# A change to a kernel

A Trainium2 kernel in raw Bass. Each change is traced through the code before it is run; then its result is given, and at the end why.

## The inputs

From the reference program:

~~~python
D_MODEL = 1024
BATCH = 1
SEQ = 256
DEPTH = 1
HEAD_DIM = 64
RWKV_HEADS = 6
RWKV_W = RWKV_HEADS * HEAD_DIM
D_DECAY_LORA = 64
D_AAA_LORA = 64
D_GATE_LORA = 128
RWKV_SPLITS = (RWKV_W, RWKV_W, RWKV_W, D_DECAY_LORA, D_AAA_LORA, D_GATE_LORA)
RWKV_COLS = sum(RWKV_SPLITS)
GN_EPS = 64e-5
NSA_Q_HEADS = 6
NSA_KV_GROUPS = 2
NSA_Q_PER_KV = NSA_Q_HEADS // NSA_KV_GROUPS
NSA_W = NSA_Q_HEADS * HEAD_DIM
NSA_KV_W = NSA_KV_GROUPS * HEAD_DIM
NSA_N_BRANCH = 3
NSA_SPLITS = (NSA_W,) + (NSA_KV_W,) * 6 + (NSA_Q_HEADS * NSA_N_BRANCH,)
NSA_COLS = sum(NSA_SPLITS)
CMP_LEN = 32
CMP_STRIDE = 16
CMP_HIDDEN = 128
SEL_LEN = 64
SEL_TOPK = 16
WINDOW = 512
Q_BLOCK = 64
FORCED_BONUS = 1e3
NEG_INF = -1e30
S5_GROUPS = 16
S5_CH = 16
S5_W = S5_GROUPS * S5_CH
S5_STATE = 64
DT_MIN = 0.001
DT_MAX = 0.1
D_MIX = RWKV_W + NSA_W + S5_W
N_IN = RWKV_COLS + NSA_COLS + S5_W
D_FF = 2816
CONV_W = 3
PLE_DIM = 256
NORM_EPS = 1e-6
DEPTH_2 = 2
N_POOL_LAYERS = DEPTH_2 // 2
ATTN_BLOCK = 128
def setup_inputs(seed=0):
    out = dict(first_inputs(seed))
    for name, value in second_inputs(seed + 1).items():
        if name != "x":
            out[name + "_2"] = value
    return out
def setup_inputs(seed=0):
    import zlib
    import numpy as np
    out = dict(_drawn_inputs(seed))
    spreads = {}
    factors = {'post_mix_norm': 3.738,
     'pre_ffn_norm': 3.498,
     'post_ffn_norm': 4.765,
     'rw_k_k': 7.73,
     'rw_k_a': 4.228,
     'rw_gn_w': 4.828,
     'rw_gn_b': 4.522,
     'cmp_pe_k': 64.0,
     'cmp_pe_v': 8.0,
     's5_lam_re': 64.0,
     's5_lam_im': 25.6,
     's5_log_dt': 26.544,
     's5_b_re': 36.896,
     's5_b_im': 35.752,
     's5_c_re': 36.808,
     's5_c_im': 36.28,
     'conv_b': 3.578,
     'ple_norm': 8.0,
     'ada_b_2': 3.27,
     'norm1_g_2': 7.089,
     'norm2_g_2': 4.892,
     'pool_scale_2': 3.654,
     'kv_norm_g_2': 8.0,
     'kv_ada_b_2': 8.0,
     'ffn_conv_b_2': 8.0}
    for name, (base, spread) in spreads.items():
        noise = np.random.default_rng([zlib.crc32(name.encode()), seed]).standard_normal(out[name].shape)
        drawn = base * np.exp(spread * noise) if base else spread * noise
        out[name] = __import__('jax').numpy.asarray(drawn.astype(out[name].dtype))
    for name, factor in factors.items():
        out[name] = (out[name] * factor).astype(out[name].dtype)
    return out
~~~

## The kernel

This version passes the check below. Parts that the changes do not touch are left out, as marked.

~~~python
import itertools
import math
from contextlib import ExitStack
import concourse.bass as bass
from concourse import mybir
F32 = mybir.dt.float32
F32R = mybir.dt.float32r
ALU = mybir.AluOpType
ACT = mybir.ActivationFunctionType
AX = mybir.AxisListType
P = 128
T = 256
D = 1024
KT = D // P
FF = 2816
FT = FF // P
HD = 64
BANKS = 8
SLOTS = 6
SLOT = 2048
# ... lines 21 to 50 left out
    def settle(self):
        for signal, value in self.open.values():
            self.eng.wait_ge(signal, value)
        self.open = {}
def two_block_kernel(nc, a, out):
    ctx = ExitStack()
    with ctx:
        sems = {}
        def sem(name):
            if name not in sems:
                sems[name] = ctx.enter_context(nc.semaphore(name))
            return sems[name]
# ... lines 63 to 102 left out
        HN, ARENA0, ARENA = SLOTS * SLOT, SLOTS * SLOT + 2 * KT * T, 27520
        def place(name, off, dtype, *dims):
            with ExitStack() as brief:
                if off:
                    brief.enter_context(nc.sbuf_tensor(name + "_offset", [P, off], F32))
                flat = brief.enter_context(nc.sbuf_tensor(name, [P, math.prod(dims)], dtype))
            return shaped(flat, *dims)
# ... lines 110 to 117 stand in the diff
            n = math.prod(dims)
            assert off + n <= ARENA, (off, dims)
            flat = arena[:, off:off + n]
            return flat if len(dims) == 1 else shaped(flat, *dims)
        def parts(name, off, *dims):
            assert off + math.prod(dims) <= ARENA
            return place(name, ARENA0 + off, F32R, *dims)
# ... lines 125 to 169 left out
        TM = [[at(M0 + 768 * i, 2, 3, P) for i in range(6)] + [at(M0 + 15360 + 768 * i, 2, 3, P) for i in range(3)],
              [at(o, 2, 3, P) for o in (2816, 3584, 4352, 5664, 6432, M0 + 17664, M0 + 18432)] +
              [place("hn_a", HN, F32, 2, 3, P), place("hn_b", HN + KT * T, F32, 2, 3, P)]]
# ... lines 173 to 175 left out
        AM = [at(M0 + 10752, 3, 2, P), place("am_1", HN + KT * T, F32, 3, 2, P)]
        AU = [at(M0 + 11520, 3, 2, P), at(1536, 3, 2, P)]
        EB, HB = at(M0, 4, 3, P), at(M0 + 1536, 4, 3, P)
        ST = at(2816, 7, 3, P)
        Pend = at(5632, 3, 8)
        assert M0 + 17664 <= ARENA
# ... lines 182 to 188 stand in the diff
        assert 13312 + FT * T <= HI0
        ct = at(5632, 2, 2, T)
        eT = at(8192, KT, T)
        eb, sqb, yb = at(6656, KT, T), at(8704, KT, T), at(10752, KT, T)
        pu = at(10240, KT, T)
# ... lines 194 to 201 left out
        hn2_lo, hn2_hi = parts("hn2_lo", 14400, KT, T), parts("hn2_hi", 16448, KT, T)
# ... lines 203 to 252 left out
        def mc(layer, which, i):
            j = 48 * layer + 8 * which + i
            return mod[:, j:j + 1]
        def kmaj(w, c0, c1, k0=0, k1=KT):
            return w.rearrange("(k p) n -> p k n", p=P)[:, k0:k1, c0:c1]
# ... lines 258 to 292 left out
        for f in range(3):
            for i in range(11):
                for x, nm in enumerate(("ug", "uu")):
                    chunk_src[nm, f, i] = k256(ffn_up[f], 11 * x + i)
                    split.add((nm, f, i))
            for m in range(4):
                for i in range(3):
                    chunk_src["down", f, m, i] = k256(ffn_down[f], m, 8 * i, min(8 * i + 8, FT))
# ... lines 301 to 333 left out
        def given_back(job):
# ... lines 335 to 344 left out
            if job[0] == "ug" and job[1] == 0:
                return sem("act_split"), job[2] + 1
            if job[0] == "uu" and job[1] > 0:
                return sem("act_split"), FT * job[1] + job[2] + 1
            if job[0] == "pg":
                return sem("h_ready"), 2 * KT + job[1] + 1
            if job[0] == "pp":
                return sem("x_split"), KT * 5 + job[1] + 1
# ... lines 353 to 358 stand in the diff
        for name, src in vecs:
            r, n, k = row0[name], src.shape[0], 0
            while k < n:
                m = min(n - k, P - (r + k) % P)
                pieces.append((r + k, m, src[k:k + m, :]))
# ... lines 364 to 372 left out
        conv_base = [0, 2 * FT, 3 * FT]
# ... lines 374 to 384 left out
        def _(pe):
# ... lines 386 to 408 left out
            def opened(job):
                bank = next_bank()
                numbered(job, bank)
                return banks[:, bank, :]
# ... lines 413 to 427 left out
            def chunk(key):
                if key not in begun:
                    in_turn(key)
                    begun.add(key)
                    if key == early[0]:
                        pe.wait_ge(sem("early_hi"), 1)
                    elif key in early:
                        pe.wait_ge(sem("early_lo"), early.index(key))
                    elif key in split:
                        pe.wait_ge(sem("lo_ready"), split_no[key] + 1)
                    else:
                        pe.wait_ge(*chunk_landed[key])
                used_at[key] = job_no[current[0]]
                chunk_used[key] = (psum_ready, used_at[key] + 1)
                if key in split or key in early:
                    k, n = KT if key in early else chunk_src[key][0].shape[1], 0
                    n = chunk_flat(key)[0].shape[1] // k
                    return [shaped(part, k, n) for part in chunk_flat(key)[1:]]
                return chunk_view(key)
            def copied(job):
                pe.wait_ge(*freed(job))
            def mm(o, l, r, start=True, stop=True, **k):
                return nc.tensor.matmul(o, l, r, start=start, stop=stop, **k)
            def close(ins, jobs=1):
                ins.then_inc(psum_ready, jobs)
# ... lines 453 to 459 left out
            def tile(job, key, c0, rhs, part=0, kts=KT, m=P, first=None, n=T):
                b = opened(job)
                w = chunk(key)[part]
                for k in range(kts):
                    if first:
                        first(k)
                    l = w[:, k, c0:c0 + m]
                    last = mm(b[0:m, 0:n], l, rhs[:, k, :], start=(k == 0), stop=(k == kts - 1))
                close(last)
            def three_passes(o, w, x, start, stop):
                (w_lo, w_hi), (x_lo, x_hi) = w, x
# ... lines 471 to 476 stand in the diff
                for k in range(KT):
                    last = three_passes(b[0:m, 0:T], [v[:, k, c0:c0 + m] for v in w], [v[:, k, :] for v in x],
                                        k == 0, k == KT - 1)
                close(last)
            def split_rows(job, outs, key, x):
                b = opened(job)
                w = chunk(key)
                for cols_, cut in outs:
                    for k in range(KT):
                        last = three_passes(b[:, cols_], [v[:, k, cut] for v in x], [v[:, k, :] for v in w],
# ... lines 487 to 491 left out
            def first_tiles(rnd, jobs, x, ks=tuple(range(KT)), ms=None, norm=None, idle=0):
                low, high = x
# ... lines 494 to 496 left out
                for job, key, c0 in jobs:
                    b = opened(job)[:, 0:T]
                    todo.append((b, [v[:, :, c0:c0 + P] for v in chunk(key)]))
                steadied(todo[0][0], idle)
                for n, k in enumerate(ks):
                    pe.wait_ge(sem("x_high"), KT * (rnd + 1) + n + 1)
                    for b, (w_lo, w_hi) in todo:
                        mm(b, w_hi[:, k, :], high[:, k, :], start=(n == 0), stop=False)
                        mm(b, w_lo[:, k, :], high[:, k, :], start=False, stop=False)
                for t, (b, (_, w_hi)) in enumerate(todo):
                    for n, k in enumerate(ks):
# ... lines 508 to 513 left out
                        last = mm(b, w_hi[:, k, :], low[:, k, :], start=False, stop=(n == KT - 1))
                    close(last, 2 if ms is not None and t == len(todo) - 1 else 1)
            def mean_square_of(i, b, sq, ks):
                for k in ks:
# ... lines 518 to 525 left out
                    for s in range(2):
                        last = mm(b[:, s:s + 1], sq[:, k, s * P:s * P + P], ones_mean[:, 0:1],
                                  start=(k == s == 0), stop=(k == KT - 1 or i == 2), skip_group_check=True)
# ... lines 529 to 542 left out
            def projection(rnd, name, key, x, ms=None, ks=tuple(range(KT)), idle=0):
                tiles = [((name, m), (key, m // 2), 128 * (m % 2)) for m in range(8)]
                first_tiles(rnd, tiles[:4], x, ks, ms[0] if ms else None, idle=idle)
                for t in tiles[4:7]:
                    split_tile(*t, x)
                if ms is None:
                    split_tile(*tiles[7], x)
                    return
                last_tile(tiles[7][0], tiles[7][1], x, ms)
            def last_tile(job, key, x, ms):
# ... lines 553 to 556 left out
                w = chunk(key)
                for k in range(KT):
                    last = three_passes(b[:, 0:T], [v[:, k, 128:256] for v in w], [v[:, k, :] for v in x],
# ... lines 560 to 569 left out
            def ada(n=1):
                for _ in range(n):
                    if ada_left:
# ... lines 573 to 582 left out
                        for k in range(KT):
                            key = ("ada", i, k // 4)
                            w = chunk(key)[0]
# ... lines 586 to 588 left out
                            last = mm(banks[q:q + 32, ADA_BANK, :], x, w[:, k % 4, :],
                                      start=(first and k < 4), stop=(final and k >= 4), tile_position=(0, q),
                                      skip_group_check=True)
# ... lines 592 to 614 left out
            xz = (hn_lo, hn_hi)
            zt = [(("rw", i) if i < 11 else ("q", i - 11), ("in", i // 2), 128 * (i % 2)) for i in range(14)]
            todo = []
            for job, key, c0 in zt[:2]:
                b = opened(job)[:, 0:T]
                todo.append((b, [v[:, :, c0:c0 + P] for v in chunk(key)]))
            for k in range(KT):
                pe.wait_ge(sem("x_high"), k + 1)
                for b, (_, w_hi) in todo:
                    mm(b, w_hi[:, k, :], hn_hi[:, k, :], start=(k == 0), stop=False)
            for k in range(KT):
                pe.wait_ge(sem("x_split"), k + 1)
                for b, (_, w_hi) in todo:
                    mm(b, w_hi[:, k, :], hn_lo[:, k, :], start=False, stop=False)
            pe.wait_ge(sem("first_lo"), 1)
            for b, (w_lo, _) in todo:
                for k in range(KT):
                    last = mm(b, w_lo[:, k, :], hn_hi[:, k, :], start=False, stop=(k == KT - 1))
# ... lines 633 to 703 left out
            def compressed_scores():
# ... lines 705 to 707 left out
                for s in range(2):
                    halves = [opened(("cs", s, x)) for x in range(2)]
# ... lines 710 to 818 left out
            def gram(name, s):
                lw, rw = {"N": (7, 6), "L": (6, 7), "MT": (8, 6), "Rb": (7, 9), "Rk": (8, 9)}[name]
                cut = slice(s * P, s * P + P)
                halves = [(opened((name, s, p)), slice(64 * p, 64 * p + 64)) for p in range(2)]
# ... lines 823 to 900 left out
            def outputs(s):
# ... lines 902 to 904 left out
                for c in range(3):
                    for p in range(2):
                        last = mm(b[64 * p:64 * p + 64, c * P:c * P + P], AU[s][:, c, 1, p * HD:p * HD + HD],
                                  KEEP[s][1][:, p, c, :], start=(c == 0), stop=False, skip_group_check=True)
                for c in range(3):
                    for p in range(2):
                        last = mm(b[64 * p:64 * p + 64, c * P:c * P + P], tok4[s][:, 3, c, p * HD:p * HD + HD],
                                  KEEP[s][2][:, p, c, :], start=False, stop=False, skip_group_check=True)
                copied(("st", 3 if s == 0 else 6))
                copied(("rt", s))
                for q in range(max(1, 4 * s), 4 * s + 4):
                    for c in range(3):
                        o = c * P + 32 * (q % 4)
                        last = mm(b[:, o:o + 32], ST[:, q - 1, c, :], W[9][:, c, 32 * q:32 * q + 32],
                                  start=False, stop=(q == 4 * s + 3), skip_group_check=True)
# ... lines 920 to 1001 left out
            projection(0, "out", "out", (hn_lo, hn_hi), (1, sqb), (3, 4, 5, 6, 7, 0, 1, 2))
# ... lines 1003 to 1010 left out
            def ffn(f, first, ms):
                tiles = [((nm, f, 2 * i + x), (nm, f, i), 128 * x) for i in range(FT // 2) for nm in ("ug", "uu")
                         for x in range(2)]
                begin = 4 if f else 3
                first_tiles(first, tiles[:begin], (hn_lo, hn_hi), norm=None if f else (2, sqb), idle=8 if f else 0)
                if f == 0:
                    for bank in kept:
                        held.remove(bank)
                    turn_of[0] = kept[0]
# ... lines 1020 to 1026 stand in the diff
                        pe.wait_ge(sem("eb_sum"), 1)
                        for s in range(2):
                            last = mm(b[:, s:s + 1], hn[:, 0, s * P:s * P + P], ones_mean[:, 0:1], start=(s == 0),
                                      skip_group_check=True)
                        close(last)
# ... lines 1032 to 1035 left out
                    outs = [opened(("down", f, 2 * m + i)) for i in range(2)]
# ... lines 1037 to 1040 left out
                    for c in range(3):
                        key = ("down", f, m, c)
                        w = chunk(key)
                        n = chunk_src[key][0].shape[1]
                        for i in range(2):
                            for k in range(n):
# ... lines 1047 to 1054 stand in the diff
                            current_job = current[0]
                            for x in range(2):
                                for s in range(2):
                                    last_banks[s, x] = opened(("fin", s, x))
                            current[0] = current_job
# ... lines 1060 to 1081 left out
            projection(2, "pg", "pleg", (hn_lo, hn_hi), (5, sqb), idle=13)
            def grouped(gq):
                for i in range(2):
                    copied(("pi", 2 * gq + i))
                for s in range(2):
                    b = opened(("pv", gq, s))
                    w = chunk(("pgrp", 0))[0]
# ... lines 1089 to 1092 left out
            def pooled(gq):
                for m in (2 * gq, 2 * gq + 1):
# ... lines 1095 to 1100 left out
                    mm(b[:, 0:BAND0], pv[:, 0, m * P:m * P + P], bands[:, gq, 0:BAND0], stop=False, skip_group_check=True)
                    close(mm(b[:, P:T], pv[:, 1, m * P:m * P + P], bands[:, gq, BAND0:BAND0 + P], start=False,
                             skip_group_check=True))
            tiles = [(("pi", m), ("pin", m // 2), 128 * (m % 2)) for m in range(8)]
            first_tiles(3, tiles[:4], (hn_lo, hn_hi), idle=9)
            split_tile(*tiles[4], (hn_lo, hn_hi))
            pe.wait_ge(sem("bands_ready"), 1)
            grouped(0)
            split_tile(*tiles[5], (hn_lo, hn_hi))
            grouped(1)
            pooled(0)
            split_tile(*tiles[6], (hn_lo, hn_hi))
            pooled(1)
            grouped(2)
            split_tile(*tiles[7], (hn_lo, hn_hi))
# ... lines 1116 to 1120 left out
            def keys(c, br, i):
                key, off = (("kv", 4 * br), 128 * i) if c == 0 else (("kv", 4 * br + c, i), 0)
                split_tile(("dk", c, br, i), key, off, (hn_lo, hn_hi))
            def queries(c, br, i):
                key, off = (("dq", 4 * br), 128 * i) if c == 0 else (("dq", 4 * br + c, i), 0)
                split_tile(("dq", c, br, i), key, off, (hn2_lo, hn2_hi))
            def values(c, br, s):
                b = opened(("dv", c, br, s))
                w = chunk(("kv", 12 + 4 * br + c))
                for k in range(KT):
                    last = three_passes(b[:, 0:T], [v[:, k, s * P:s * P + P] for v in (hn_lo, hn_hi)],
# ... lines 1132 to 1170 left out
            def dil_values(i):
# ... lines 1172 to 1181 left out
                for kt in range(s + 1):
                    for br in range(3):
                        for x in range(2):
                            col_ = HD * (2 * (hp % 2) + x)
                            last = mm(b[64 * x:64 * x + 64, 0:P], dv[:, c % 2, kt, br, col_:col_ + HD],
                                      dpt[s][x][:, 3 * kt + br, :], start=(kt == br == 0), stop=(kt == s and br == 2),
                                      skip_group_check=True)
                pe.wait_ge(sem("dil_rec"), i + 1)
                for x in range(2):
                    last = mm(b[64 * x:64 * x + 64, P:2 * P], dst[:, i % 4, 2, x:x + 1].broadcast_to([P, HD]), ident[:, :],
                              skip_group_check=True)
                close(last)
            first_tiles(6, [(("dk", 0, br, i), ("kv", 4 * br), 128 * i) for br in range(2) for i in range(2)],
                        (hn_lo, hn_hi), idle=8)
# ... lines 1196 to 1206 left out
            def out_passes(m, bank, ks):
                w = chunk(("do", m // 2))
                cut = slice(128 * (m % 2), 128 * (m % 2) + 128)
                for k in ks:
                    last = three_passes(banks[:, bank, 0:T], [v[:, k, cut] for v in w], (hn_lo[:, k, :], hn_hi[:, k, :]),
# ... lines 1212 to 1250 left out
            def take(job):
                eng.wait_ge(psum_ready, job_no[job] + 1)
                return bank_of(job)
# ... lines 1254 to 1303 left out
        def _(pool):
# ... lines 1305 to 1336 left out
            raw, low, high = chunk_flat(early[0])
            pool.wait_ge(sem("early_hi"), 1)
            led.emit(g.tensor_tensor(low, raw, high.bitcast(F32), ALU.subtract), sem("first_lo"))
# ... lines 1340 to 1421 left out
            def low_parts(keys):
                for key in keys:
                    raw, low, high = chunk_flat(key)
                    pool.wait_ge(sem("hi_ready"), split_no[key] + 1)
                    led.emit(g.tensor_tensor(low, raw, high.bitcast(F32), ALU.subtract), sem("lo_ready"))
# ... lines 1427 to 1441 left out
            for n, (l, sc, gn) in enumerate(((0, 1, cols("norm1", 8)), (0, 4, cols("norm2", 8)), (2, 1, cols("kv_norm", 8)),
                                             (1, 1, cols("norm1", 8, 8)))):
                c0 = 48 * l + 8 * sc
# ... lines 1445 to 1457 left out
        def _(dve):
# ... lines 1459 to 1479 left out
            def take(job):
                modulation_before(job)
                return take0(job)
# ... lines 1483 to 1485 left out
            def tt(o, x, y, op, signal=None, value=None):
                led.emit(v.tensor_tensor(o, x, y, op), signal, value)
# ... lines 1488 to 1490 left out
            def stt(o, x, s, y, op0, op1, signal=None, value=None):
                led.emit(v.scalar_tensor_tensor(out=o, in0=x, scalar=s, in1=y, op0=op0, op1=op1), signal, value)
# ... lines 1493 to 1497 left out
            def low_part(n, low, x, high):
                dve.wait_ge(sem("x_high"), KT + n + 1)
                tt(low, x, high.bitcast(F32), SUB, sem("x_split"))
# ... lines 1501 to 1523 left out
            def scaled_parts(i, gain, rnd, high, low, signal, shift=None, slots=None):
                wide, x = slots or norm_scale(i)
                n = len(x)
                for step in range(KT + n - 1):
# ... lines 1528 to 1532 left out
                    if step >= n - 1:
# ... lines 1534 to 1536 left out
                        if shift is None:
                            tt(low[:, k, :], y, high[:, k, :].bitcast(F32), SUB, sem("x_split"))
# ... lines 1539 to 1547 left out
            def early_low(c):
                raw, low, high = chunk_flat(early[c])
                dve.wait_ge(sem("early_hi"), c + 1)
                tt(low, raw, high.bitcast(F32), SUB, sem("early_lo"))
# ... lines 1552 to 1557 left out
            scaled_parts(0, lambda k: first_gain[:, k:k + 1], -1, hn_hi, hn_lo, sem("x_scaled"),
# ... lines 1559 to 1762 left out
            for i in range(3, 12):
# ... lines 1764 to 1804 left out
                elif i == 9:
# ... lines 1806 to 1812 left out
                    for c in range(3):
                        stt(W[5][:, c, :], rr[:, c, :], col("r_k", c), kk_[:, c, :], MUL, MUL,
                            sem("bonus_in") if c == 2 else None)
                    tt(W[7], W[4], W[3], MUL)
                    stt(W[6].rearrange("p a b -> p (a b)"), W[4].rearrange("p a b -> p (a b)"), -1.0,
# ... lines 1818 to 1865 left out
            for k in range(3, 8):
                low_part(k - 3, hn_lo[:, k, :], hn[:, k, :], hn_hi[:, k, :])
# ... lines 1868 to 1873 left out
            def block(q):
                s, r = q // 4, q % 4
                b = three(take(("H", s, r)))
                for c in range(3):
                    o = ST[:, 0, c, :] if q == 0 else HB[:, r, c, :]
                    stt(o, b[:, c, :], Pend[:, c, q:q + 1], head_ones[:, :], MUL, MUL,
# ... lines 1880 to 1890 left out
            def state(q):
                b = three(take(("st", q)))
                for c in range(3):
                    stt(ST[:, q, c, :], b[:, c, :], Pend[:, c, q:q + 1], HB[:, q % 4, c, :], MUL, ADD,
# ... lines 1895 to 1921 left out
            for c in range(3):
                stt(gw[c], zs[:, c, :], col("gn_w", c), gw[c], MUL, MUL)
            settle()
            for c in range(3):
                stt(gw[c], gw[c], col("gn_b", c), W[11][:, c, :], ADD, ADD)
# ... lines 1927 to 1929 left out
            for c in range(3):
                low_part(5 + c, hn_lo[:, c, :], gw[c], hn_hi[:, c, :])
            def add_normed_split(i, gain, y, rnd, high, low, next_gain=None):
                wide, x = norm_scale(i)
                scaled = []
                for k in range(KT + 2):
                    if k < KT:
                        if k >= 3:
                            dve.wait_ge(sem("x_split"), KT * (rnd + 1) + k - 2)
                        stt(x[k % 3], y[:, k, :], col(gain, k), wide, MUL, MUL)
# ... lines 1940 to 1943 left out
                    if k >= 2:
                        dve.wait_ge(sem("h_copied"), KT * (rnd - 1) + k - 1)
                        if next_gain is None:
                            tt(low[:, k - 2, :], x[(k - 2) % 3], high[:, k - 2, :].bitcast(F32), SUB, sem("x_split"))
                        else:
                            stt(low[:, k - 2, :], x[(k - 2) % 3], col(next_gain, k - 2), high[:, k - 2, :].bitcast(F32),
                                MUL, SUB, sem("x_split"))
            def ffn(f):
                W0, B0, n = (row0["conv_w"], row0["conv_b"], 44) if f == 0 else \
# ... lines 1953 to 1960 stand in the diff
                    else:
                        placed(("uu", f, j))
                    other, y = ct[:, u, 1 if f == 0 else 0, :], in_psum(j)
                    tt(act_hi[:, j, :], other, y, MUL)
                    tt(y, other, y, MUL, sem("act_ready"))
                def act_low(j):
                    dve.wait_ge(sem("act_ready"), FT * f + j + 1)
                    tt(act_lo[:, j, :], in_psum(j), act_hi[:, j, :].bitcast(F32), SUB, sem("act_split"))
# ... lines 1969 to 1974 stand in the diff
                            act_low(between)
                    dve.wait_ge(sem("conv_own"), conv_base[f] + (4 * (j // 2) + 2 * x + j % 2 if f == 0 else j) + 1)
                    t = ct[:, j % 2, x, :]
                    w = W0 + 22 * x + j
                    stt(t[:, 1:T], b[:, 0:T - 1], par[:, w + n:w + n + 1], t[:, 1:T], MUL, ADD)
# ... lines 1980 to 1983 left out
                    stt(t[:, 2:T], b[:, 0:T - 2], par[:, w:w + 1], t[:, 2:T], MUL, ADD,
# ... lines 1985 to 1987 left out
                for j in range(0, FT, 2):
# ... lines 1989 to 1997 left out
                    product(j + 1)
                    if f == j == 0:
                        modulation_before(("uu", 0, 2))
                act_low(FT - 1)
# ... lines 2002 to 2007 stand in the diff
            def modulated(i, n, rnd, low, high, shift, **k):
                return scaled_parts(i, lambda k: gsc[:, 8 * n + k:8 * n + k + 1], rnd, high, low, sem("x_scaled"), shift, **k)
            for k in range(1, 6):
                add_square(1, k, sqb)
            add_normed_split(1, "post_mix", yb, 1, hn_hi, hn_lo, "pre_ffn")
# ... lines 2013 to 2032 left out
            for k in range(KT):
                stt(eb[:, k, :], eb[:, k, :], col("ple_norm", k), wide, MUL, MUL, sem("eb_scaled"))
            for k in range(1, 6):
                add_square(3, k, sqb)
            add_normed_split(3, "post_ffn", yb, 2, hn_hi, hn_lo)
            dve.wait_ge(sem("h_copied"), 2 * KT)
            settle()
            gated = []
            for m in range(KT + 1):
                if m < KT:
                    dve.wait_ge(sem("pg_act"), m + 1)
                    g = bank_of(("pg", m))[:, 0:T]
                    stt(g, g, 1.0, eb[:, m, :], ADD, MUL)
                    gated.append((g, led.count["dve_own"]))
                if m:
                    g, n = gated[m - 1]
                    own_done(n)
                    stt(h[:, m - 1, :], g, 0.5, h[:, m - 1, :], MUL, ADD, sem("h_ready"))
# ... lines 2051 to 2053 left out
            modulated(5, 0, 3, hn_lo, hn_hi, 0)
# ... lines 2055 to 2070 left out
            for m in range(8):
                b = take(("po", m))
                stt(h[:, m, :], b[:, 0:T], mc(0, 2, m), h[:, m, :], MUL, ADD, *freed(("po", m)))
# ... lines 2074 to 2076 left out
            modulated(6, 1, 5, hn_lo, hn_hi, 24)
            ffn(1)
            settle()
            wide, _ = modulated(7, 2, 6, hn_lo, hn_hi, 96)
# ... lines 2081 to 2083 left out
            def dil_bias(i):
# ... lines 2085 to 2088 left out
                for job, brs in (("da", (0, 1)), ("db", (2,))) if s else (("da", (0, 1, 2)),):
                    for x in range(2):
                        b = take((job, i, x))
                        for n, br in enumerate(brs):
                            stt(dsc[s][:, x, br * nk:br * nk + nk], bdist[:, br, s, 0:nk],
# ... lines 2094 to 2129 left out
            for m in (6, 7):
                low_part(64 + m, hn_lo[:, m, :], attn[:, m, :], hn_hi[:, m, :])
            for m in range(8):
                b = take(("dw", m))
                stt(h[:, m, :], b[:, 0:T], mc(1, 2, m), h[:, m, :], MUL, ADD, *freed(("dw", m)))
# ... lines 2135 to 2137 left out
            modulated(8, 4, 9, hn_lo, hn_hi, 72)
# ... lines 2139 to 2148 left out
        def _(act_):
# ... lines 2150 to 2153 left out
            def af(o, x, func=ACT.Identity, signal=None, value=None, **k):
                led.emit(nc.scalar.activation(o, x, func, **k), signal, value)
            def sums_before(job):
                while sum_jobs and job_no[sum_jobs[0]] < job_no[job]:
                    aj = sum_jobs.pop(0)
                    af(late_sums if aj[1] else sums, take0(aj), ACT.Identity, *freed(aj))
# ... lines 2160 to 2162 left out
            def reach(job, limit=99):
                sums_before(job)
                while high_done[0] < len(split_order) and limit:
# ... lines 2166 to 2181 left out
                    raw, _, high = chunk_flat(key)
                    af(high, raw, ACT.Identity, sem("hi_ready"))
                    high_done[0] += 1
            def take(job):
                reach(job)
                return take0(job)
# ... lines 2188 to 2190 left out
            def high_part(x_hi, x, **k):
                af(x_hi, x, ACT.Identity, sem("x_high"), **k)
# ... lines 2193 to 2221 left out
            def early_high(c):
# ... lines 2223 to 2225 left out
                raw, _, high = chunk_flat(early[c])
                af(high, raw, ACT.Identity, sem("early_hi"))
# ... lines 2228 to 2240 left out
            def rw(i):
                b = take(("rw", i))
                af(zs[:, i, :], b[:, 0:T], ACT.Identity, sem("shift_own"), scale=omm(i))
# ... lines 2244 to 2246 left out
            def vtok_(s):
                b = take(("vtok", s))
                af(vtok[:, s, :], b[:, 0:T], ACT.Identity, *freed(("vtok", s)))
            def kc_(i):
                b = take(("kc", i))
                for g in range(2):
                    group = b[64 * g:64 * g + 64, :]
                    af(kcs[0:64, 2 * i + g, :], group[:, 0:T])
                    af(kcs[64:128, 2 * i + g, 0:T - 1], group[:, 1:T], ACT.Identity,
                       *(freed(("kc", i)) if g else (None, None)))
            def kd_(i):
                b = take(("kd", i))
                for g in range(2):
                    for x in range(2):
                        af(kd[64 * x:64 * x + 64, 2 * i + g, :], b[64 * g:64 * g + 64, 0:T], ACT.Identity,
                           *(freed(("kd", i)) if g == x == 1 else (None, None)))
            def u_(i):
                b = take(("u", i))
                af(uT[:, i, :], b[:, 0:T], ACT.Identity, *freed(("u", i)))
# ... lines 2266 to 2282 left out
            for i in range(4):
                q = slice(32 * i, 32 * i + NCMP)
                af(chid[q, :], b[q, 0:P], ACT.Identity, *(freed(("cmq",)) if i == 3 else (None, None)))
# ... lines 2286 to 2290 left out
            af(kcT[:, :, :], shaped(b[:, 0:30], 2, NCMP), ACT.Identity, *freed(("kcT",)))
# ... lines 2292 to 2303 left out
            def nsa_copy(i):
# ... lines 2305 to 2308 left out
                af(npt[:, u].rearrange("p (a b) c -> p a b c", a=2)[:, :, 0:s + 1, :],
                   shaped(b, 2, 2, P)[:, :, 0:s + 1, :], ACT.Identity, *freed(("np", i)))
            nsa_exp(0)
            for i in range(12):
# ... lines 2313 to 2329 left out
                elif i == 7:
# ... lines 2331 to 2333 left out
                    for c in range(3):
                        b = take(("gp", c))
                        af(W[10][:, c, :], b[:, 0:T], ACT.Identity, *freed(("gp", c)))
# ... lines 2337 to 2345 left out
            for c in range(3):
                b = take(("oT", c))
                high_part(hn_hi[:, 3 + c, :], b[:, 0:T])
                af(hn[:, 3 + c, :], b[:, 0:T], ACT.Identity, *freed(("oT", c)))
# ... lines 2350 to 2352 left out
            for s in range(2):
                for p in range(2):
                    act_.wait_ge(sem("tri_first"), 2 * s + p + 1)
                    b = take(("L", s, p))
                    af(TM[s][3][:, p], shaped(b[:, 0:384], 3, P), ACT.Identity, *freed(("L", s, p)))
            def tokens_out(s, xs):
                for x in xs:
                    b = take(("tk", s, x))
                    o = AM[s][:, :, 0, :] if x == 0 else tok4[s][:, x]
                    af(o, shaped(b[:, 0:384], 3, P), ACT.Identity, *freed(("tk", s, x)))
            for name, _l, _r, add, dst_ in INV:
                if add is None:
                    for s in range(2):
                        b = take((name, s, 1))
                        af(tmat(s, dst_)[:, 1], shaped(b[:, 0:384], 3, P), ACT.Identity, *freed((name, s, 1)))
                if name in ("Y1", "Ya"):
                    tokens_out(0, (0, 1) if name == "Y1" else (2, 3))
            def solved(s):
                b = take(("au", s, 1))
                af(AU[s][:, :, :, HD:P], shaped(b[:, 0:384], 3, 2, HD), ACT.Identity, *freed(("au", s, 1)))
            def outputs(s):
                b = take(("ol", s))
                af(zs[:, 0:3, s * P:s * P + P], shaped(b[:, 0:384], 3, P), ACT.Identity, *freed(("ol", s)))
# ... lines 2376 to 2381 left out
            def ple(m):
                b = take0(("pl", m))
                af(eb[:, m, :], b[:, 0:T], ACT.Identity, *freed(("pl", m)))
            for c in range(3):
                af(zs[:, 3 + c, :], take0(("gm", c))[:, 0:T], ACT.Square, sem("gn_sq"))
            for c in range(3):
                af(zs[:, c, :], bank_of(("gm", c))[:, 0:T], ACT.Identity, *freed(("gm", c)))
# ... lines 2389 to 2397 left out
            def out_squares(i, jobs, y, k0=0):
                sqrt_table()
                for k, job in enumerate(jobs, k0):
# ... lines 2401 to 2403 left out
                    af(y[:, k, :], b[:, 0:T], ACT.Identity, *freed(job))
            def modulate(i, n, high, sh, slots=None):
                high_parts(i, n, high, lambda k: mod[:, sh + k:sh + k + 1], slots)
            def ffn(f):
                W0, B0, n = (row0["conv_w"], row0["conv_b"], 44) if f == 0 else \
                    (row0["fconv_w"] + 66 * (f - 1), row0["fconv_b"] + 22 * (f - 1), 22)
                def own(x, j):
                    if f == 0:
                        if j or x:
                            reach((("ug", "uu")[x], f, j))
                        act_.wait_ge(sem("normed"), 4 * (j // 2) + 2 * x + j % 2 + 1)
# ... lines 2415 to 2420 stand in the diff
                    af(ct[:, j % 2, x, :], b[:, 0:T], ACT.Identity, sem("conv_own"), scale=par[:, w:w + 1],
                       bias=par[:, bc:bc + 1])
                def gated(j):
                    if f or j:
                        reach(("uu", f, j))
                    t = ct[:, j % 2, 0, :]
                    if f == 0:
                        act_.wait_ge(sem("conv_done"), j + 1)
                        af(bank_of(("ug", f, j))[:, T:2 * T], t, ACT.Gelu_apprx_tanh, sem("gate_act"))
# ... lines 2430 to 2442 stand in the diff
            root(1)
            ple(2)
            x = norm_slots(1)
            for k in range(KT):
                if k == 0:
# ... lines 2448 to 2451 left out
                af(h[:, k, :], x[k % 3], ACT.Identity, sem("h_copied"))
# ... lines 2453 to 2456 left out
            af(wide_sb, take0(("wd", 2))[:, 0:T], ACT.Identity, *freed(("wd", 2)))
            ffn(0)
            act_.wait_ge(psum_ready, job_no["uu", 0, FT - 1] + 1)
# ... lines 2460 to 2466 left out
            for k in range(KT):
                act_.wait_ge(sem("h_ready"), 8 + k + 1)
                high_part(hn_hi[:, k, :], x[k % 3])
                af(h[:, k, :], x[k % 3], ACT.Identity, sem("h_copied"))
# ... lines 2471 to 2484 left out
            def pool_in(m):
                b = take(("pi", m))
                af(pu[:, m, :], b[:, 0:T], ACT.Identity, *freed(("pi", m)))
            def grouped(gq):
                b = take(("pv", gq, 0))
                af(pv[:, 0, gq * T:gq * T + T], b[:, 0:T], ACT.Identity, *freed(("pv", gq, 0)))
            def pooled(m):
                b = take(("pp", m))
                high_part(eT_hi[:, m, :], b[:, 0:T], scale=col("pool_scale", m))
                af(b[:, T:2 * T], b[:, 0:T], ACT.Identity, sem("pp_scaled"), scale=col("pool_scale", m))
# ... lines 2495 to 2520 left out
            def keys_out(c, br, i):
                b = take(("dk", c, br, i))
                af(dk[:, c % 2, 2 * br + i, :], b[:, 0:T], ACT.Identity, *freed(("dk", c, br, i)))
            def values_out(c, br, s):
                b = take(("dv", c, br, s))
                af(dv[:, c % 2, s, br, :], b[:, 0:T], ACT.Identity, *freed(("dv", c, br, s)))
            def queries_out(c, br, i):
                b = take0(("dq", c, br, i)) if (c, i) == (3, 1) else take(("dq", c, br, i))
                af(dq[:, c % 2, 2 * br + i, :], b[:, 0:T], ACT.Identity, *freed(("dq", c, br, i)), scale=0.125)
# ... lines 2530 to 2566 left out
            for i in range(16):
                if i >= 2:
                    act_.wait_ge(psum_ready, job_no["dy", i - 2] + 1)
                for x in range(2):
                    b = take(("dp", i, x, 0)) if 0 < i < 12 else take0(("dp", i, x, 0))
                    af(dpt[i % 2][x][:, 0:3, :], shaped(b[:, 0:384], 3, P), ACT.Identity, *freed(("dp", i, x, 0)))
# ... lines 2573 to 2589 left out
            for k in range(KT):
# ... lines 2591 to 2593 left out
                af(h_last[:, k, :], h[:, k, :], ACT.Identity, sem("h_gained"), scale=col("final", k))
            root(9)
            act_.wait_ge(sem("rs_small"), NORM_ORDER.index(9) + 1)
            for x in range(2):
                b = take0(("fin", 1, x))
                af(outt[:, 1, 512 * x:512 * x + 512], b, ACT.Identity, *freed(("fin", 1, x)), scale=rs_of(9)[:, 3:4])
# ... lines 2600 to 2621 left out
~~~

## The check

Each version is built for the chip and then run in the instruction-level simulator with its race detector on. The run must end, and the outputs must be finite and agree with the reference within bounds. A version can fail by a data race, a semaphore race, a deadlock, NaN or inf, wrong values, a read of memory that it has not written, or a refusal by the build. The simulator fills memory that was never written with NaN and refuses most reads of bytes that still belong to an earlier tile.

## Change 1, to the kernel above

~~~diff
--- before.py
+++ after.py
@@ -110,8 +110,8 @@
         ring = place("ring", 0, F32, SLOTS, SLOT)
         ring_lo = place("ring_lo", 0, F32R, SLOTS, SLOT)
         hn = place("hn", HN, F32, KT, T)
-        hn_lo = place("hn_lo", HN, F32R, KT, T)
-        hn_hi = place("hn_hi", HN + KT * T, F32R, KT, T)
+        hn_pair = place("hn_pair", HN, F32R, 2, KT, T)
+        hn_lo, hn_hi = hn_pair[:, 0], hn_pair[:, 1]
         h_last = place("h_last", HN + KT * T, F32, KT, T)
         arena = place("arena", ARENA0, F32, 1, ARENA)[:, 0, :]
         def at(off, *dims):
@@ -182,7 +182,8 @@
         HI0 = ARENA - HI_SLOTS * SLOT
         ring_hi = parts("ring_hi", HI0, HI_SLOTS, SLOT)
         act = at(0, FT, T)
-        act_lo, act_hi = parts("act_lo", 0, FT, T), parts("act_hi", 13312, FT, T)
+        act_pair = parts("act_pair", 0, 2, 13312)[:, :, 0:FT * T].rearrange("p a (t n) -> p a t n", n=T)
+        act_lo, act_hi = act_pair[:, 0], act_pair[:, 1]
         early_pair = parts("early_hi", M0 + 6144, 2, SLOT)
         early_hi = [early_pair[:, 0, :], early_pair[:, 1, :], parts("early_third", M0 + 17664, 1, SLOT)[:, 0, :]]
         eT_lo, eT_hi = parts("eT_lo", 8192, KT, T), parts("eT_hi", 0, KT, T)
@@ -353,6 +354,8 @@
             if job[0] == "gw":
                 return sem("x_split"), KT + 6 + job[1]
             return None
+        def half_no(x, f, j):
+            return 2 * (FT - 2) * (f - 1) + 4 * (j // 2 - 1) + 2 * x + j % 2 + 1
         def freed(job):
             return given_back(job) or (bank_free[bank_no[job]], free_rank[job])
         pieces = []
@@ -471,6 +474,17 @@
                 mm(o, w_hi, x_hi, start=start, stop=False)
                 mm(o, w_hi, x_lo, start=False, stop=False)
                 return mm(o, w_lo, x_hi, start=False, stop=stop)
+            def two_passes(b, w, pair, high, start, stop):
+                w_lo, w_hi = w
+                mm(b, w_hi, pair, start=start, stop=False, skip_group_check=True)
+                return mm(b[:, T:2 * T], w_lo, high, start=False, stop=stop, skip_group_check=True)
+            def paired_tile(job, key, c0):
+                b = opened(job)
+                w = chunk(key)
+                for k in range(KT):
+                    last = two_passes(b, [v[:, k, c0:c0 + P] for v in w], hn_pair[:, :, k, :], hn_hi[:, k, :],
+                                      k == 0, k == KT - 1)
+                close(last)
             def split_tile(job, key, c0, x, m=P):
                 b = opened(job)
                 w = chunk(key)
@@ -1020,7 +1034,10 @@
                     spread(2, False)
                     ada_columns()
                 for t in tiles[begin:]:
-                    split_tile(*t, (hn_lo, hn_hi))
+                    if f:
+                        paired_tile(*t)
+                    else:
+                        split_tile(*t, (hn_lo, hn_hi))
                 for m in range(4):
                     if f == 0 and m == 2:
                         b = opened(("ms", 4))
@@ -1047,8 +1064,13 @@
                                 t = 8 * c + k
                                 if m == 0 and i == 0:
                                     pe.wait_ge(sem("act_split"), FT * f + t + 1)
-                                last = three_passes(outs[i][:, 0:T], [v[:, k, i * P:i * P + P] for v in w],
-                                                    (act_lo[:, t, :], act_hi[:, t, :]), t == 0, t == FT - 1)
+                                halves = [v[:, k, i * P:i * P + P] for v in w]
+                                if f and 2 * m + i < 7:
+                                    last = two_passes(outs[i], halves, act_pair[:, :, t, :], act_hi[:, t, :],
+                                                      t == 0, t == FT - 1)
+                                else:
+                                    last = three_passes(outs[i][:, 0:T], halves, (act_lo[:, t, :], act_hi[:, t, :]),
+                                                        t == 0, t == FT - 1)
                             if c == 2:
                                 close(last, 2 if m == i == 0 else 1)
                         if f == 2 and (m, c) == (3, 1):
@@ -1953,8 +1975,15 @@
                     (row0["fconv_w"] + 66 * (f - 1), row0["fconv_b"] + 22 * (f - 1), 22)
                 def in_psum(j):
                     return bank_of(("ug", f, j))[:, T:2 * T] if f == 0 else bank_of(("uu", f, j))[:, 0:T]
+                def joined(x, j):
+                    b = take((("ug", "uu")[x], f, j))
+                    dve.wait_ge(sem("half_copied"), half_no(x, f, j))
+                    tt(b[:, 0:T], b[:, T:2 * T], ct[:, j % 2, 1, :], ADD, sem("half_joined"))
                 def product(j):
                     u = j % 2
+                    if f and j > 1:
+                        joined(1, j)
+                        settle()
                     dve.wait_ge(sem("gate_act"), FT * f + j + 1)
                     if f:
                         take(("uu", f, j))
@@ -1969,6 +1998,8 @@
                 def convolved(x, j, between=None):
                     nm = ("ug", "uu")[x]
                     b = take((nm, f, j))
+                    if f and j > 1:
+                        joined(x, j)
                     if f == 0:
                         tt(b[:, 0:T], b[:, 0:T], wide_sb, MUL, sem("normed"))
                         if between is not None:
@@ -2002,6 +2033,9 @@
                 if f:
                     for m in range(8):
                         b = take(("down", f, m))
+                        if m < 7:
+                            stt(h[:, m, :], b[:, T:2 * T], mc(f - 1, 5, m), h[:, m, :], MUL, ADD)
+                            settle()
                         stt(h[:, m, :], b[:, 0:T], mc(f - 1, 5, m), h[:, m, :], MUL, ADD, *freed(("down", f, m)))
                         if 2 <= m <= 6:
                             add_square(7 if f == 1 else 9, m - 1, hn)
@@ -2415,6 +2449,8 @@
                         b = bank_of((("ug", "uu")[x], f, j))
                     else:
                         b = take(("ug", f, j))
+                        if j > 1:
+                            act_.wait_ge(sem("half_joined"), half_no(x, f, j))
                     if j >= 2:
                         act_.wait_ge(sem("act_ready" if x or f else "gate_act"), FT * f + j - 1)
                     w, bc = W0 + 2 * n + 22 * x + j, B0 + 22 * x + j
@@ -2430,13 +2466,29 @@
                     else:
                         act_.wait_ge(*freed(("ug", f, j)))
                         af(t, t, ACT.Silu, sem("gate_act"))
+                def half_copy(x, j):
+                    b = take((("ug", "uu")[x], f, j))
+                    if x == 0 and j > 3:
+                        act_.wait_ge(sem("half_joined"), half_no(1, f, j - 2))
+                    af(ct[:, j % 2, 1, :], b[:, 0:T], ACT.Identity, sem("half_copied"))
                 for j in range(0, FT, 2):
+                    paired = f and j
+                    if paired:
+                        half_copy(0, j)
                     own(0, j)
+                    if paired:
+                        half_copy(0, j + 1)
+                        gated(j)
                     own(0, j + 1)
-                    gated(j)
+                    if paired:
+                        half_copy(1, j)
+                    else:
+                        gated(j)
                     if f == 0:
                         own(1, j)
                     gated(j + 1)
+                    if paired:
+                        half_copy(1, j + 1)
                     if f == 0:
                         own(1, j + 1)
             out_squares(1, [("out", m) for m in range(8)], yb)
~~~

### Trace

1. The hunks, in order.
- `hn_lo`, `hn_hi` become halves of one F32R tensor `hn_pair` at `HN`, shape [P, 2, 8, 256].
- `act_lo`, `act_hi` become halves of `act_pair`, arena offset 0, shape (2, 13312), cut to `FT * T`.
- `half_no(x, f, j)` numbers the new semaphores `half_copied` and `half_joined`.
- `two_passes` and `paired_tile`: one matmul over a whole bank, one into `T:2 * T`.
- TensorE `ffn`: `paired_tile` for `tiles[begin:]` when f > 0.
- Down projection: `two_passes` for f > 0 and output < 7.
- VectorE `joined`, called in `product` and `convolved` for f > 0, j > 1; it uses `ct[:, j % 2, 1, :]`.
- VectorE epilogue: an extra `stt` from `b[:, T:2 * T]` for m < 7.
- ScalarE `own` waits on `half_joined`; new `half_copy`; the loop is reordered.

2. Addresses. `hn_pair[:, 1]` starts at `HN + 2048`, the old `hn_hi`. `act_pair` spans 26624 words, within `ARENA` 27520; its second half starts at 13312 as before, and `FT * T` = 5632. The declared range covers `ct`, `eb` and others, but the cut views address only words 0–5631 and 13312–18943. `place` releases its allocation at once, so no space is added. Writers now write through the new tensors' views, the same names the matmuls read.

3. Arithmetic. `mm(b, w_hi, pair)` streams [P, 2, 256]: columns 0:256 get `w_hi·x_lo`, columns 256:512 get `w_hi·x_hi`, 512 fp32 in total, exactly one bank. The Trainium skill, "PSUM — Partial Sum Buffer", states that a first matmul clears the written-bits of its bank and overwrites. The k = 0 matmul covers all 512 columns and sets their bits, so `w_lo·x_hi` adds into 256:512. The two halves sum to the three old terms. The stride of 13312 elements is below 32768. In the down loop `outs[0]` and `outs[1]` are separate banks, each started at t = 0.

4. Which tiles are paired? With `begin` = 4, the first four tiles are ug0, ug1, uu0, uu1, so paired means j ≥ 2, matching `j > 1` and `paired = f and j`. Down outputs 0–6 are paired, matching `m < 7`; output 7 keeps `three_passes` and a single `stt`. Adding `half·gate` twice to `h` is linear, with `settle()` between the two writes of `h[:, m, :]`; `freed` stays on the last read of the bank.

5. Operand legality. `tt(b[:, 0:T], b[:, T:2 * T], ct[...], ADD)` has one PSUM tensor input, one SBUF input, and an fp32 PSUM output, which fits the rule of at most one PSUM input. `half_copy` reads PSUM and writes SBUF. For f > 0 the printed lines used only `ct[:, u, 0, :]`, so slot 1 is free for scratch.

6. Semaphore numbers. ScalarE copies per pair in the order (0,j), (0,j+1), (1,j), (1,j+1). For f = 1, j = 2 these are 1, 2, 3, 4 and `half_no` gives 1, 2, 3, 4. At j = 10: 17–20; at j = 20: 37–40. For f = 2 the base is 2·20 = 40, so 41 follows. VectorE must join in the same order, meaning convolved(0,j), convolved(0,j+1), product(j), product(j+1). The VectorE loop body is partly left out; `product(j + 1)` and the final `act_low(FT - 1)` are printed.

7. Deadlock, pair j = 2, f = 1. ScalarE: copy 1; `own(0,2)` waits for joined 1; copy 2; `gated(2)` waits for `freed(ug 2)`, given by convolved(0,2); `own(0,3)` waits for joined 2; copy 3; `gated(3)`; copy 4. VectorE: joined 1 needs copy 1, the `stt` needs `conv_own` of own(0,2), joined 2 needs copy 2, product(2) needs copy 3 and `gate_act`, product(3) needs copy 4. Each need is issued on ScalarE before anything that waits on its result. `reach(("uu", f, 2))` in `gated(2)` precedes `own(0,3)` now; it handles weight chunks ahead of uu 2, and its waits are left out. `own(0,j)` waits for `act_ready` of product(j−2), from the previous pair. No cycle shows in the printed lines.

8. Bank collisions. On a ug bank: ScalarE copy, then VectorE join after `half_copied`, then ScalarE `own` after `half_joined`, then VectorE `stt` after `conv_own`. On a uu bank: copy, join, `settle()`, product. The two engines alternate under semaphores throughout.

9. Same-engine read after write. In `convolved`, the `stt` reads `b[:, 0:T - 1]` that the join wrote. It waits on `conv_own`, which follows `own`'s wait on `half_joined`, so the join is complete. In `product`, `settle()` waits on the open signals of VectorE.

10. Scratch `ct[:, 0, 1, :]`, overwrite after read. Writers are copy(0,j) and copy(1,j); readers are joined(0,j) and joined(1,j). Copy(1,j) follows `own(0,j)`, which waited for joined(0,j). Copy(0,j) for j > 3 waits for `half_no(1, f, j - 2)`: j = 4 waits for 3, the join (1,2). Copy(0,2) has no earlier join in this f.

11. Scratch `ct[:, 1, 1, :]`. Copy(1,j+1) follows `own(0,j+1)`, which waited for joined(0,j+1). Does copy(0,3) need a wait? No join of slot 1 precedes it in this f. Copy(0,5) waits for `half_no(1,f,3)` = 4; copy(0,21) waits for (1,19) = 36. Write after write on ScalarE is chained through the same joins, since each join waited on the earlier copy. Across f = 1 to f = 2, ug tiles of f = 2 depend on `h`, which depends on all of the f = 1 down projection and therefore on the joins.

12. First use in f = 1 of slot 1 words (5888–6143, 6400–6655). Earlier users, such as f = 0 `ct`, complete long before ug 2 of f = 1 closes, through the data chain. For f = 2 the placements of the attention buffers are left out; `take(ug)` follows `modulated(8)`, which follows the attention output.

13. The wider bank write. Paired jobs now write columns 256:512. `opened` takes a bank through `next_bank`, whose waits are left out; frees are per job and bank. For uu with f > 0 the bank is given back by `act_split`, after `act_low`, which comes after the join read of 256:512. For ug, the free is on the last `stt`, after the join.

14. Down waits. `act_split` at t covers `act_lo[:, t]`, and `act_low` read `act_hi[:, t]` after `act_ready`; the paired read needs both and keeps the same wait.

15. Weighing. No printed line gives a certain fault. The remaining risks are possible only: a cycle through the unprinted `reach` waits after moving `gated(j)`, and the order of the unprinted VectorE loop. The riskiest new access is the reuse of `ct[:, j % 2, 1, :]`, closed by `act_.wait_ge(sem("half_joined"), half_no(1, f, j - 2))` and by the wait in `own`. The forecast is a pass.

Verdict before the run: it passes the check (chance of passing: 72 in 100).

### Result

The version passed the check. It also gave the right result on a Trainium2 chip.

## Why change 1 passed

A near version read memory that it had not written, or went out of bounds:

~~~text
RuntimeError: Attempt to read data for sbuf tensor hn_pair (id: 43) accessed memory that's potentially conflicting with
  - hn_lo (line 108, 
~~~

From that version to this one:

~~~diff
--- before.py
+++ after.py
@@ -111,7 +111,6 @@
         ring_lo = place("ring_lo", 0, F32R, SLOTS, SLOT)
         hn = place("hn", HN, F32, KT, T)
-        hn_lo = place("hn_lo", HN, F32R, KT, T)
-        hn_hi = place("hn_hi", HN + KT * T, F32R, KT, T)
         hn_pair = place("hn_pair", HN, F32R, 2, KT, T)
+        hn_lo, hn_hi = hn_pair[:, 0], hn_pair[:, 1]
         h_last = place("h_last", HN + KT * T, F32, KT, T)
         arena = place("arena", ARENA0, F32, 1, ARENA)[:, 0, :]
@@ -184,6 +183,6 @@
         ring_hi = parts("ring_hi", HI0, HI_SLOTS, SLOT)
         act = at(0, FT, T)
-        act_lo, act_hi = parts("act_lo", 0, FT, T), parts("act_hi", 13312, FT, T)
         act_pair = parts("act_pair", 0, 2, 13312)[:, :, 0:FT * T].rearrange("p a (t n) -> p a t n", n=T)
+        act_lo, act_hi = act_pair[:, 0], act_pair[:, 1]
         early_pair = parts("early_hi", M0 + 6144, 2, SLOT)
         early_hi = [early_pair[:, 0, :], early_pair[:, 1, :], parts("early_third", M0 + 17664, 1, SLOT)[:, 0, :]]
~~~

The new matmuls read both halves of a split value through one tensor: `hn_pair[:, :, k, :]` in `paired_tile` and `act_pair[:, :, t, :]` in the down loop. `place` releases its allocation at once, so several names can cover the same bytes. The simulator refuses most reads of bytes that still belong to another tensor; that rule comes from the check and the message.

The near version kept `place("hn_lo", HN, F32R, KT, T)` and `hn_hi` as tensors of their own beside `hn_pair`. The low and high parts were written under those names, and nothing wrote `hn_pair`. The message names exactly this pair: a read of `hn_pair` conflicting with `hn_lo`. The read is likely the first `paired_tile` at f = 1, tile ug 2. The addresses coincide (`HN` and `HN + 2048`).

The line `hn_lo, hn_hi = hn_pair[:, 0], hn_pair[:, 1]` makes every writer write `hn_pair` itself. `act_lo, act_hi = act_pair[:, 0], act_pair[:, 1]` does the same for `act_pair`; a failure there without it is likely, not run. The alias `hn` over the low half stays, protected because the lo and hi views are rewritten before the F32R reads.

The trace in hindsight. Step 2 decided it: the writers use views of `hn_pair` and `act_pair`, the names the matmuls read. Step 15 named the `ct` scratch as the riskiest access instead; the near version broke on the naming. The pass settles the two open doubts: the order of the VectorE loop (step 6) and a cycle through `reach` (step 7). Steps 6, 7, 12 and 13 rested on left-out lines: the loop body, the `reach` waits, the attention placements and `next_bank`.

To carry over. When a change adds a wider tensor over bytes that already have names, so that one matmul reads both halves, check that the writers write through views of that same tensor before its first read.
